# A change to a kernel

A Trainium2 kernel in raw Bass for eight cores. Each change is traced through the code before it is run; then its result is given, and at the end why.

## The inputs

From the reference program:

~~~python
D_MODEL = 1024
BATCH = 8
SEQ = 2048
DEPTH = 2
CHUNK = 64
N_MIXERS = 2
N_A = (DEPTH + 1) // 2
N_B = DEPTH // 2
GMLP_BLOCK = 128
D_GATE = 2 * D_MODEL
A_GROUPS = 8
A_GROUP_DIM = D_GATE // A_GROUPS
CONV_WIDTH = 3
D_FF = 4 * D_MODEL
LN_EPS = 1e-5
DEEPNORM_ALPHA = (2.0 * DEPTH) ** 0.25
DEEPNORM_BETA = (8.0 * DEPTH) ** -0.25
kernel_name = "hybrid_sgu_shortconv_deepnorm_trunk"
def setup_inputs(seed: int = 0) -> dict:
    key = jax.random.key(seed)
    ks = jax.random.split(key, 20)
    f32 = jnp.float32
    nrm = lambda k, shape, scale: jax.random.normal(k, shape, f32) * scale
    x = jax.random.normal(ks[0], (BATCH, SEQ, D_MODEL), f32)
    ln_g = 1.0 + nrm(ks[1], (DEPTH, 2, D_MODEL), 0.02)
    ln_b = nrm(ks[2], (DEPTH, 2, D_MODEL), 0.02)
    a_w_in = nrm(ks[3], (N_A, D_MODEL, 2 * D_GATE), D_MODEL ** -0.5)
    a_b_in = nrm(ks[4], (N_A, 2 * D_GATE), 0.02)
    a_v_g = 1.0 + nrm(ks[5], (N_A, D_GATE), 0.02)
    a_v_b = nrm(ks[6], (N_A, D_GATE), 0.02)
    a_w_s = nrm(ks[7], (N_A, A_GROUPS, GMLP_BLOCK, GMLP_BLOCK), GMLP_BLOCK ** -0.5)
    a_b_s = 1.0 + nrm(ks[8], (N_A, A_GROUPS, GMLP_BLOCK), 0.02)
    a_w_out = nrm(ks[9], (N_A, D_GATE, D_MODEL), DEEPNORM_BETA * D_GATE ** -0.5)
    a_b_out = nrm(ks[10], (N_A, D_MODEL), 0.02)
    b_w_in = nrm(ks[11], (N_B, D_MODEL, 3 * D_MODEL), D_MODEL ** -0.5)
    b_conv = nrm(ks[12], (N_B, CONV_WIDTH, D_MODEL), CONV_WIDTH ** -0.5)
    b_w_out = nrm(ks[13], (N_B, D_MODEL, D_MODEL), DEEPNORM_BETA * D_MODEL ** -0.5)
    mlp_w1 = nrm(ks[14], (DEPTH, D_MODEL, D_FF), D_MODEL ** -0.5)
    mlp_w2 = nrm(ks[15], (DEPTH, D_FF, D_MODEL), DEEPNORM_BETA * D_FF ** -0.5)
    return {"x": x, "ln_g": ln_g, "ln_b": ln_b,
            "a_w_in": a_w_in, "a_b_in": a_b_in, "a_v_g": a_v_g, "a_v_b": a_v_b,
            "a_w_s": a_w_s, "a_b_s": a_b_s, "a_w_out": a_w_out, "a_b_out": a_b_out,
            "b_w_in": b_w_in, "b_conv": b_conv, "b_w_out": b_w_out,
            "mlp_w1": mlp_w1, "mlp_w2": mlp_w2}
~~~

## The kernel

This version passes the check below. Parts that the changes do not touch are left out, as marked.

~~~python
from contextlib import ExitStack
import numpy as np
import concourse.bass as bass
import concourse.mybir as mybir
from concourse.bass_utils import run_bass_kernel_spmd
F32 = mybir.dt.float32
BF16 = mybir.dt.bfloat16
AF = mybir.ActivationFunctionType
ALU = mybir.AluOpType
D = 1024
SEQ = 2048
NB = 8
TH = 1024
NT = TH // 128
ALPHA = float((2.0 * 2) ** 0.25)
EPS = 1e-5
ENGINES = ("pe", "act", "dve", "pool", "sp")
GEMM = 0.2165
RATE = 0.27
LAT = {"pe": 0.30, "act": 0.28, "dve": 0.25, "pool": 0.30, "sp": 0.3}
WINDOW = 3
BACKLOG_URGENT = 6.0
BACKLOG_AHEAD = 1.0
URGENT = 20.0
PACE_FROM = 30.0
XT_TIME = 3.2
XT_YIELD = 9.0
class Op:
    __slots__ = ("eng", "fn", "is_dma", "stream", "idx", "eidx", "deps", "succ", "cost", "xfer", "table",
                 "waits", "signal", "sig_val", "dma_val", "lst", "fin", "known", "alts", "start", "held")
    def __init__(self, alts, is_dma, stream, xfer, table):
        self.alts = alts
        eng = min(alts, key=lambda e: alts[e][1])
        self.eng = eng
        self.fn, cost, _ = alts[eng]
        self.held = False
        self.is_dma = is_dma
        self.stream = stream
        self.cost = cost
        self.xfer = xfer
        self.table = table
# ... lines 42 to 47 left out
class Prog:
    def __init__(self):
        self.ops = []
        self.eng_ops = {e: [] for e in ENGINES}
        self.last_writer = {}
        self.readers = {}
        self.dma_streams = {}
        self.bank_busy = {}
    def add(self, eng, fn, reads=(), writes=(), is_dma=False, stream=None, cost=0.2, xfer=0.0, table=None, lock=None):
        if lock is None:
            lock = eng == "pool" and not is_dma
        return self.record({eng: (fn, cost, lock)}, reads, writes, is_dma, stream, xfer, table)
    def either(self, alts, reads=(), writes=()):
        return self.record({e: (fn, cost, lock) for e, fn, cost, lock in alts}, reads, writes, False, None, 0.0, None)
    def record(self, alts, reads, writes, is_dma, stream, xfer, table):
        op = Op(alts, is_dma, stream, xfer, table)
        eng = op.eng
# ... lines 65 to 77 left out
        def need(src, raw):
            if src is None or src is op:
                return
            prev = deps.get(src.idx)
            deps[src.idx] = (src, raw if prev is None else (prev[1] or raw))
# ... lines 83 to 89 left out
        for s_, _ in op.deps:
# ... lines 91 to 97 left out
    def delay(self, op):
        return op.cost + LAT[op.eng] + (op.xfer / RATE + 2.0 if op.is_dma else 0.0)
# ... lines 100 to 129 left out
        table = None
# ... lines 131 to 233 left out
    def finalize(self):
        self.schedule()
        known = {e: {} for e in ENGINES}
        for op in self.order:
# ... lines 238 to 249 left out
            for k, (v, src) in sorted(need.items(), key=lambda kv: -kv[1][1].fin):
# ... lines 251 to 256 left out
                if k[0] == "dma":
                    op.waits.append(("dma", src.stream, v))
                else:
                    src.signal = True
                    op.waits.append(("eng", src, None))
            op.known = dict(mine)
        for e in ENGINES:
# ... lines 264 to 269 left out
    def emit_engine(self, name, eng, sem_eng, sem_dma):
        for op in self.eng_ops[name]:
            for kind, a, b in op.waits:
                if kind == "dma":
                    eng.wait_ge(sem_dma[a], b)
                else:
                    eng.wait_ge(sem_eng[a.eng], a.sig_val)
            ins = op.fn(eng)
            if op.is_dma:
                ins.then_inc(sem_dma[op.stream], 16)
            elif op.signal:
                ins.then_inc(sem_eng[name], 1)
def _fblocks(w):
    K, N = w.shape
    nf = N // 128
    return np.ascontiguousarray(w.reshape(K // 128, 128, nf, 128).transpose(2, 1, 0, 3).reshape(nf, 128, (K // 128) * 128))
def _tblock(w, r0, nr, c0):
    nk = nr // 128
    return w[r0:r0 + nr, c0:c0 + 512].reshape(nk, 128, 512).transpose(1, 0, 2).reshape(128, nk * 512)
def prepare_weights(inp):
# ... lines 290 to 296 left out
    wsm = np.concatenate([_fblocks(a_w_in[:, :2048]), _fblocks(b_w_in[:, :1024]), _fblocks(w1[0]), _fblocks(w1[1])], axis=0)
# ... lines 298 to 301 left out
    for cb in range(2):
        big.append(_tblock(a_w_out, 0, 2048, cb * 512))
    for l in range(2):
        for fh in range(2):
            for cb in range(2):
                big.append(_tblock(w2[l], fh * 2048, 2048, cb * 512))
    big.append(np.concatenate([_tblock(b_w_out, 0, 1024, 0), _tblock(b_w_out, 0, 1024, 512)], axis=1))
    for i in (1, 2):
        big.append(np.concatenate([_tblock(b_w_in, 0, 1024, i * 1024), _tblock(b_w_in, 0, 1024, i * 1024 + 512)], axis=1))
    wbig = np.ascontiguousarray(np.stack(big, axis=0))
# ... lines 312 to 328 left out
    rows[11] = f(inp["a_b_s"])[0].reshape(1024)
    wsT = np.ascontiguousarray(f(inp["a_w_s"])[0].transpose(2, 0, 1).reshape(128, 1024))
    return {"wsm": wsm, "wbig": wbig, "cols": cols, "rows": rows, "wsT": wsT}
SM_BASE = {"a_u": 0, "b_in": 16, "w1_0": 24, "w1_1": 56}
BIG_BASE = {"a_v": 0, "a_out": 2, "w2_0": 4, "w2_1": 8, "b_out": 12, "b_in_c": 13, "b_in_h": 14}
NCOLS = 73
NSM = 7
O_DMA = (0, 1, 2, 3, 4, 5)
X_DMA = (0, 1, 2, 3, 4, 5, 6, 7)
B_DMA = (0, 1, 2)
M_DMA = (0, 1, 2, 3, 4, 5, 6, 7)
KEEP_O = 3
GROUPS = ((0, 2), (2, 2), (4, 2), (6, 2))
V_SPREAD = ((0, 0, 0, 0), (0, 0, 0, 0), (0, 0, 0, 2), (2, 2, 2, 2), (2, 2, 2, 2), (2, 2, 2, 2), (2, 2, 2, 2), (2, 2, 2, 2))
SPREAD = ((2, 2), (2, 2), (1, 2), (1, 2), (1, 2), (1, 2), (2, 1), (0, 0))
G0 = 7
A_ATOMS = [0, 2, 512, 514, 1024, 1026, 1028, 1536, 1540, 2048, 2052]
def A_(lo, hi):
    return [("A", a) for a, b in zip(A_ATOMS, A_ATOMS[1:]) if a < hi and b > lo]
def B_(i):
    return [("B", i, 0), ("B", i, 1)]
def X_(tt):
    return [("xres", tt, 0), ("xres", tt, 1)]
def build_nc(layers=(0, 1)):
    nc = bass.Bass("TRN2", target_bir_lowering=False)
    x_d = nc.dram_tensor("x", [SEQ, D], F32, kind="ExternalInput")
    wsm_d = nc.dram_tensor("wsm", [88, 128, 1024], F32, kind="ExternalInput")
    wbig_d = nc.dram_tensor("wbig", [15, 128, 8192], F32, kind="ExternalInput")
    cols_d = nc.dram_tensor("cols", [128, NCOLS], F32, kind="ExternalInput")
    rows_d = nc.dram_tensor("rows", [12, 1024], F32, kind="ExternalInput")
    wsT_d = nc.dram_tensor("wsT", [128, 1024], F32, kind="ExternalInput")
    out_d = nc.dram_tensor("out", [SEQ, D], F32, kind="ExternalOutput")
    x_ap = x_d.ap()
    out_ap = out_d.ap()
    wsm_ap = wsm_d.ap()
    wbig_ap = wbig_d.ap()
    def row_bc(r0, n, parts=128):
        return bass.AP(rows_d, r0, [[0, parts], [1, n]])
    es = ExitStack()
    with es:
        def sb(name, shape, dt):
            return es.enter_context(nc.sbuf_tensor(name, shape, dt))
        xres = sb("xres", [128, NT, D], F32)
        xT = sb("xT", [128, 8, TH], BF16)
        H = sb("H", [128, 16, TH], BF16)
        wbig = [sb(f"wbig{i}", [128, 16, 512], BF16) for i in range(4)]
        wsm = [sb(f"wsm{i}", [128, 8, 128], BF16) for i in range(NSM)]
        scrA = sb("scrA", [128, 2052], F32)
        scrB = [sb(f"scrB{i}", [128, 1024], F32) for i in range(2)]
        t1 = [sb(f"t1_{i}", [128, 512], F32) for i in range(2)]
        xball = sb("xball", [128, 3 * D], BF16)
        xb = ([xball[:, i * D:(i + 1) * D] for i in range(3)]
              + [scrB[i].bitcast(BF16)[:, j * D:(j + 1) * D] for i in range(2) for j in range(2)])
        xb_keys = [("xb", i) for i in range(3)] + [("B", i, j) for i in range(2) for j in range(2)]
        lnc = sb("lnc", [128, 2, D], F32)
# ... lines 384 to 387 left out
        ident = sb("ident", [128, 128], BF16)
        cols = sb("cols_sb", [128, NCOLS], F32)
        convst = sb("convst", [128, 8, 2], F32)
        st = [sb(f"st{i}", [128, 4, 6], F32) for i in range(2)]
        mv = [sb(f"mv{i}", [128, 2], F32) for i in range(2)]
        rs = [sb(f"rs{i}", [128, 1], F32) for i in range(2)]
# ... lines 394 to 396 left out
        psum = [es.enter_context(nc.psum_tensor(f"ps{i}", [128, 512], F32)) for i in range(8)]
        vn = ([xres[:, i, :].bitcast(BF16) for i in range(4)] + [s_.bitcast(BF16)[:] for s_ in scrB]
              + [xres[:, 4 + i, :].bitcast(BF16) for i in range(2)])
        vn_keys = [X_(i) for i in range(4)] + [B_(0), B_(1), X_(4), X_(5)]
        vraw = [scrA[:, 0:2048], xres[:, 6:8, :].rearrange("p a b -> p (a b)")]
        vraw_keys = [[A_(q * 512, (q + 1) * 512) for q in range(4)], [[("xres", 6 + q // 2, q % 2)] for q in range(4)]]
        P = Prog()
        state = {"bank": 0, "sm": 0, "big": 0, "t1": 0, "xb": 0, "stat": 0, "ost": 0, "t1s": 0, "csb": 0}
        pend_T = []
        todo_x = []
        def next_bank():
            b = state["bank"] % 8
            state["bank"] += 1
            assert not P.bank_busy.get(b, False)
            return b
        def use_sm(blk):
            slot = state["sm"] % NSM
            state["sm"] += 1
            P.add("pool", lambda e: e.dma_start(out=wsm[slot][:].rearrange("p a b -> p (a b)"), in_=wsm_ap[blk]),
                  writes=[("ws", slot)], is_dma=True, stream=("ws", slot), cost=0.55, xfer=0.52)
            return slot
        def use_big(blk):
            slot = state["big"] % 4
            state["big"] += 1
            for q in range(4):
                P.add("pool", lambda e, q=q: e.dma_start(
                    out=wbig[slot][:, 4 * q:4 * q + 4, :].rearrange("p a b -> p (a b)"),
                    in_=wbig_ap[blk][:, q * 2048:(q + 1) * 2048]),
                    writes=[("wb", slot, q)], is_dma=True, stream=("wb", slot, q), cost=0.55, xfer=1.05)
            return slot
        def load_x(h, tt, queue="sp"):
            r0 = (h * NT + tt) * 128
            P.add(queue, lambda e: e.dma_start(out=xres[:, tt, :], in_=x_ap[r0:r0 + 128, :]),
                  writes=X_(tt), is_dma=True, stream=("xr", tt, queue), cost=0.7, xfer=0.52)
        xb_plan = []
        def next_xb():
            if xb_plan:
                return xb_plan.pop(0)
            xs = state["xb"] % 3
            state["xb"] += 1
            return xs
        def cast_x(h, tt):
            xs = next_xb()
            assert all(x_ != xs for x_, _ in pend_T)
            if h == 1:
                r0 = (NT + tt) * 128
                P.add("pool", lambda e: e.dma_start(out=xb[xs], in_=x_ap[r0:r0 + 128, :]),
                      writes=[xb_keys[xs]], is_dma=True, stream=("xbl", xs), cost=0.55, xfer=0.52)
            else:
                P.add("dve", lambda e: e.tensor_copy(xb[xs], xres[:, tt, :]),
                      reads=X_(tt), writes=[xb_keys[xs]], cost=0.82)
            if h == 1 and tt in X_DMA:
                dma_T(xs, tt)
            else:
                pend_T.append((xs, tt))
        def dma_T(xs, tt):
            P.add("sp", lambda e: e.dma_start_transpose(out=xT[:, :, tt * 128:(tt + 1) * 128], in_=xb[xs]),
                  reads=[xb_keys[xs]], writes=[("xT", tt, 0), ("xT", tt, 1)], is_dma=True, stream=("xt", xs),
                  cost=0.7, xfer=0.8)
        def load_row(dst, key, r0, stream):
            P.add("sp", lambda e: e.dma_start(out=dst, in_=row_bc(r0, 1024)), writes=key, is_dma=True,
                  stream=stream, cost=0.4, xfer=0.8)
        def load_ln_consts(idx):
            load_row(lnc[:, 0, :], ["lnc_g"], idx * 1024, "lncg")
            load_row(lnc[:, 1, :], ["lnc_b"], (4 + idx) * 1024, "lncb")
        def flush_T(keep=0, upto=NT):
            while len(pend_T) > keep and pend_T[0][1] <= upto:
                xs, tt = pend_T.pop(0)
                bks = (next_bank(), next_bank())
                def tr(e, xs=xs, bks=bks):
                    ins = None
                    for c in range(8):
                        ins = e.matmul(psum[bks[c // 4]][:, (c % 4) * 128:(c % 4 + 1) * 128],
                                       xb[xs][:, c * 128:(c + 1) * 128], ident[:], start=True, stop=True)
                    return ins
                P.add("pe", tr, reads=[xb_keys[xs], "ident"], writes=[("ps", bks[0]), ("ps", bks[1])], cost=0.5)
                for q in range(2):
                    P.add("act", lambda e, q=q, tt=tt, bks=bks: e.activation(
                        out=xT[:, 4 * q:4 * q + 4, tt * 128:(tt + 1) * 128],
                        in_=psum[bks[q]][:].rearrange("p (c t) -> p c t", c=4), func=AF.Copy),
                        reads=[("ps", bks[q])], writes=[("xT", tt, q)], cost=0.6)
        def emit_ln(h, tt, mode, on_pe):
            z = xres[:, tt, :]
            zk = X_(tt)
            s = state["stat"] % 2
            state["stat"] += 1
            for i in range(2):
                P.add("dve", lambda e, i=i: e.bn_stats(st[s][:, i, :], z[:, i * 512:(i + 1) * 512]), reads=[zk[i]],
                      writes=[("st", s, i)], cost=0.65)
            P.add("dve", lambda e: e.bn_aggr(mv[s][:], st[s][:, 0:2, :]), reads=[("st", s, 0), ("st", s, 1)],
                  writes=[("mv", s)], cost=0.21)
            P.add("act", lambda e: e.activation(out=rs[s][:], in_=mv[s][:, 1:2], func=AF.Sqrt, bias=EPS),
                  reads=[("mv", s)], writes=[("rs", s)], cost=0.2, table="sqrt")
            P.add("dve", lambda e: e.reciprocal(rs[s][:], rs[s][:]), reads=[("rs", s)], writes=[("rs", s)], cost=0.17)
            out, ok = z, zk
            if mode == "final":
                o = state["ost"] % 2
                state["ost"] += 1
                out, ok = scrB[o][:], B_(o)
            P.add("dve", lambda e: e.scalar_tensor_tensor(out=z, in0=z, scalar=mv[s][:, 0:1], in1=lnc[:, 0, :],
                                                           op0=ALU.subtract, op1=ALU.mult),
                  reads=zk + [("mv", s), "lnc_g"], writes=zk, cost=1.22)
            P.add("dve", lambda e: e.scalar_tensor_tensor(out=out, in0=z, scalar=rs[s][:], in1=lnc[:, 1, :],
                                                           op0=ALU.mult, op1=ALU.add),
                  reads=zk + [("rs", s), "lnc_b"], writes=ok, cost=1.22)
            if mode == "final":
                r0 = (h * NT + tt) * 128
                P.add("sp", lambda e: e.dma_start(out=out_ap[r0:r0 + 128, :], in_=out), reads=ok, is_dma=True,
                      stream=("out", o), cost=0.4, xfer=0.52)
            else:
                xs = next_xb()
                assert all(x_ != xs for x_, _ in pend_T)
                P.either([("act", lambda e: e.activation(out=xb[xs], in_=z, func=AF.Copy), 1.06, False),
                          ("dve", lambda e: e.tensor_copy(xb[xs], z), 0.7, True)],
                         reads=zk, writes=[xb_keys[xs]])
                if on_pe:
                    pend_T.append((xs, tt))
                else:
                    dma_T(xs, tt)
        def gemm_F(slot, tb):
            bk = next_bank()
            if isinstance(slot, tuple):
                _, bs, dc = slot
                e0, c0 = (dc // 4) * 8, (dc % 4) * 128
                w = [wbig[bs][:, e0 + kc, c0:c0 + 128] for kc in range(8)]
                wk = [("wb", bs, e0 // 4), ("wb", bs, e0 // 4 + 1)]
            else:
                w = [wsm[slot][:, kc, :] for kc in range(8)]
                wk = [("ws", slot)]
            def mm(e):
                ins = None
                for kc in range(8):
                    ins = e.matmul(psum[bk][:], w[kc], xT[:, kc, tb * 512:(tb + 1) * 512],
                                   start=(kc == 0), stop=(kc == 7))
                return ins
            P.add("pe", mm, reads=wk + [("xT", tb * 4 + i, q) for i in range(4) for q in range(2)],
                  writes=[("ps", bk)], cost=8 * GEMM)
            return bk
        todo = []
        def bias_banks():
            bks = [next_bank() for _ in range(4)]
            def mm(e):
                ins = None
                for q in range(4):
                    ins = e.matmul(psum[bks[q]][:], ones_bf[32 * q:32 * q + 32, :], bhl[32 * q:32 * q + 32, :],
                                   start=True, stop=False)
                return ins
            P.add("pe", mm, reads=["bhl", "ones"], writes=[("ps", b) for b in bks], cost=0.35)
            return bks
        def gemm_T(tt, slot, ent0, nk, src, src_keys, opened=None, between=None):
            bk = next_bank() if opened is None else opened
            for g in range(0, nk, 8):
                def mm(e, g=g):
                    ins = None
                    for kc in range(g, min(g + 8, nk)):
                        ins = e.matmul(psum[bk][:], src[:, kc, tt * 128:(tt + 1) * 128],
                                       wbig[slot][:, ent0 + kc, :],
                                       start=(kc == 0 and opened is None), stop=(kc == nk - 1))
                    return ins
                rd = [("wb", slot, q) for q in range((ent0 + g) // 4, (ent0 + g + 7) // 4 + 1)]
                rd += src_keys(g, min(g + 8, nk))
                P.add("pe", mm, reads=rd, writes=[("ps", bk)], cost=8 * GEMM)
                if between is not None:
                    for _ in range(between[g // 8]):
                        if todo:
                            fn, args = todo.pop(0)
                            fn(*args)
            return bk
        def h_keys(tt):
            return lambda a, b: [("H", kc, tt) for kc in range(a, b)]
        def x_keys(tt):
            return lambda a, b: [("xT", tt, 0), ("xT", tt, 1)]
        def f_groups(n, g0):
            out = [list(range(g0))]
            while out[-1][-1] < n - 1:
                a = out[-1][-1] + 1
                out.append(list(range(a, min(a + 2, n))))
            return out
        def f_phase(blocks, evac):
            for gi, grp in enumerate(f_groups(len(blocks), G0)):
                slots = {i: use_sm(blocks[i]) for i in grp}
                for tb in range(2):
                    for k, i in enumerate(grp):
                        bk = gemm_F(slots[i], tb)
                        evac(i, tb, bk, gi == 0 and tb == 0)
                        if gi == 0 and tb == 0 and k in (1, 2, 3, 4):
                            flush_T(keep=max(0, len(pend_T) - 1))
                            if todo_x:
                                cast_x(0, todo_x.pop(0))
                    if gi == 0 and tb == 0:
                        flush_T()
        for tt in range(4):
            load_x(0, tt)
        P.add("sp", lambda e: e.dma_start(out=cols[:], in_=cols_d.ap()), writes=["cols"], is_dma=True, stream="c0",
              cost=0.4, xfer=0.04)
        for tt in range(4, NT):
            load_x(0, tt, "pool")
        P.add("dve", lambda e: e.memset(t1[0][:, 0:128], 1.0), writes=[("t1", 0)])
# ... lines 595 to 604 left out
        def init_layer0():
            P.add("pool", lambda e: e.dma_start(out=wsT[:].rearrange("p a b -> p (a b)"), in_=wsT_d.ap()),
                  writes=["wsT"], is_dma=True, stream="c1", cost=0.7, xfer=0.52)
            P.add("dve", lambda e: e.memset(wsT[64:128, :, 0:64], 0.0), reads=["wsT"], writes=["wsT"], cost=0.5)
            load_row(lnc[:, 1, :], ["lnc_b"], 11 * 1024, "lncb")
            row = scrA[:, 0:512]
            ak = A_(0, 512)
            P.add("dve", lambda e: e.memset(row, 0.0), writes=ak, cost=0.3)
            for q in range(4):
                P.add("sp", lambda e, q=q: e.dma_start(out=scrA[32 * q:32 * q + 2, 0:512],
                                                       in_=row_bc(9 * 1024 + q * 512, 512, parts=2)),
                      reads=ak, writes=[("bq", q)], is_dma=True, stream=f"c3{q}", cost=0.4, xfer=0.01)
            bq = [("bq", q) for q in range(4)]
            hi = scrB[1][:, 0:512]
            P.add("dve", lambda e: e.tensor_copy(bhl[:], row), reads=ak + bq, writes=["bhl"], cost=0.4)
            P.add("dve", lambda e: e.tensor_copy(hi, bhl[:]), reads=["bhl"], writes=B_(1), cost=0.4)
            P.add("dve", lambda e: e.tensor_tensor(row, row, hi, op=ALU.subtract),
                  reads=B_(1) + bq, writes=ak, cost=0.7)
            P.add("dve", lambda e: e.tensor_tensor(hi, hi, row, op=ALU.subtract), reads=ak, writes=B_(1), cost=0.7)
            P.add("dve", lambda e: e.scalar_tensor_tensor(out=bhl[:], in0=hi, scalar=sel[:], in1=row,
                                                          op0=ALU.mult, op1=ALU.add),
                  reads=B_(1) + ak + ["sel"], writes=["bhl"], cost=0.75)
        def init_bias2(g0):
            bk = next_bank()
            def mm(e):
                ins = None
                for i in range(4):
                    ins = e.matmul(psum[bk][:, i * 128:(i + 1) * 128], ones_bf[:], wsT[:, g0 + i, :],
                                   start=True, stop=True)
                return ins
            P.add("pe", mm, reads=["ones", "wsT"], writes=[("ps", bk)], cost=0.24)
            for i in range(4):
                g = g0 + i
                for c in (2 * g, 2 * g + 1):
                    P.add("dve", lambda e, g=g, i=i, c=c: e.scalar_tensor_tensor(
                        out=bias2[:, c, :], in0=psum[bk][:, i * 128:(i + 1) * 128], scalar=cols[:, 32 + c:33 + c],
                        in1=lnc[:, 1, g * 128:(g + 1) * 128], op0=ALU.mult, op1=ALU.add),
                        reads=[("ps", bk), "cols", "lnc_b"], writes=[("bias2", c)], cost=0.35)
        for h in range(2):
            for li, l in enumerate(layers):
                last_layer = (li == len(layers) - 1)
                if li == 0 and h == 0:
                    for tt in range(7):
                        cast_x(0, tt)
                        if tt < 4:
                            flush_T()
                    todo_x.append(7)
                if l == 0:
                    def evac_u(fc, tb, bk, early):
                        P.add("act", lambda e: e.activation(
                            out=H[:, fc, tb * 512:(tb + 1) * 512], in_=psum[bk][:], func=AF.Gelu,
                            bias=cols[:, fc:fc + 1]),
                            reads=[("ps", bk), "cols"], writes=[("H", fc, tb * 4 + i) for i in range(4)], cost=0.69,
                            table="gelu")
                    f_phase([SM_BASE["a_u"] + fc for fc in range(16)], evac_u)
                    if h == 0:
                        init_layer0()
                    vs = (use_big(BIG_BASE["a_v"]), use_big(BIG_BASE["a_v"] + 1))
                    os_ = (use_big(BIG_BASE["a_out"]), use_big(BIG_BASE["a_out"] + 1))
                    def v_cb(tt, cb, bank):
                        r, rk = vraw[tt % 2], vraw_keys[tt % 2]
                        bk = gemm_T(tt, vs[cb // 2], (cb % 2) * 8, 8, xT, x_keys(tt), opened=bank)
                        P.add("act", lambda e: e.activation(
                            out=r[:, cb * 512:(cb + 1) * 512], in_=psum[bk][:], func=AF.Gelu),
                            reads=[("ps", bk)], writes=rk[cb], cost=0.6, table="gelu")
                    def v_stat(tt):
# ... lines 671 to 688 left out
                    def v_norm(tt, s):
                        r, rk = vraw[tt % 2], vraw_keys[tt % 2]
                        P.either([("dve", lambda e: e.tensor_scalar(vn[tt], r, mv[s][:, 0:1], rs[s][:],
                                                                    op0=ALU.subtract, op1=ALU.mult), 1.35, True),
                                  ("act", lambda e: e.activation(out=vn[tt], in_=r, func=AF.Identity, scale=rs[s][:],
                                                                 bias=nm[s][:]), 2.1, False)],
                                 reads=sum(rk, []) + [("mv", s), ("rs", s), ("nm", s)], writes=vn_keys[tt])
                    def sgu(t0, n, c):
                        bk = next_bank()
                        w = n * 128
                        def mm(e):
                            ins = None
                            for i in range(n):
                                ins = e.matmul(psum[bk][:, i * 128:(i + 1) * 128],
                                               vn[t0 + i][:, c * 128:(c + 1) * 128],
                                               wsT[:, c // 2, :], start=True, stop=True)
                            return ins
# ... lines 706 to 723 left out
                        P.either([("pool", lambda e: e.tensor_tensor(hs, t, hs, op=ALU.mult), 0.12 + 0.00211 * w, True),
                                  ("dve", lambda e: e.tensor_tensor(hs, t, hs, op=ALU.mult), 0.07 + 0.00127 * w, True)],
                                 reads=tk + hk, writes=hk)
                    def out_cb(tt, cb, between):
                        bk = gemm_T(tt, os_[cb], 0, 16, H, h_keys(tt), between=between)
                        P.add("dve", lambda e: e.scalar_tensor_tensor(
                            out=xres[:, tt, cb * 512:(cb + 1) * 512], in0=xres[:, tt, cb * 512:(cb + 1) * 512],
                            scalar=ALPHA, in1=psum[bk][:], op0=ALU.mult, op1=ALU.add),
                            reads=[("ps", bk), ("xres", tt, cb)], writes=[("xres", tt, cb)], cost=0.69)
                    def out_ln(tt):
                        emit_ln(h, tt, "normal", tt not in O_DMA)
                        flush_T(keep=KEEP_O)
                    def step(n):
                        for _ in range(n):
                            if todo:
                                fn, args = todo.pop(0)
                                fn(*args)
                    ends = {t0 + n - 1: (t0, n) for t0, n in GROUPS}
                    for tt in range(NT):
# ... lines 743 to 751 left out
                        if tt in ends:
                            if tt == NT - 1:
                                last = ends[tt]
                            else:
                                todo.extend((sgu, ends[tt] + (c,)) for c in range(16))
                    def load_brow(dst, keys, stream):
                        load_row(dst, keys, 8 * 1024, stream)
                        P.add("act", lambda e: e.activation(out=dst, in_=dst, func=AF.Copy, scale=1.0 / ALPHA),
                              reads=keys, writes=keys, cost=1.06)
                    def load_res(tt, row, keys):
                        load_x(h, tt)
                        P.add("pool", lambda e: e.dma_start(out=xres[:, tt, :], in_=row, accum_op=ALU.add),
                              reads=X_(tt) + keys, writes=X_(tt), is_dma=True, stream=("xa", tt), cost=0.55, xfer=0.6)
# ... lines 765 to 780 left out
                else:
                    load_ln_consts(2)
                    ch = {"c": use_big(BIG_BASE["b_in_c"]), "h": use_big(BIG_BASE["b_in_h"])}
                    bo = use_big(BIG_BASE["b_out"])
                    def f_dc(dc, tb):
                        sb_ = use_sm(SM_BASE["b_in"] + dc)
                        hs = dc % 2
                        hb = hs * 1026
                        cs = state["csb"] % 2
                        state["csb"] += 1
                        lo = hb + 2
                        bc_ = gemm_F(("wb", ch["c"], dc), tb)
                        P.add("act", lambda e: e.activation(out=scrB[0][:, cs * 512:(cs + 1) * 512], in_=psum[bc_][:],
                                                            func=AF.Copy),
                              reads=[("ps", bc_)], writes=[("B", 0, cs)], cost=0.6)
                        if tb == 0 and h == 0:
                            P.add("dve", lambda e: e.memset(scrA[:, hb:hb + 2], 0.0), writes=A_(hb, hb + 2), cost=0.07)
                        else:
                            P.add("dve", lambda e: e.tensor_copy(scrA[:, hb:hb + 2], convst[:, dc, :]),
                                  reads=[("convst", dc)], writes=A_(hb, hb + 2), cost=0.17)
                        bh_ = gemm_F(("wb", ch["h"], dc), tb)
                        P.add("dve", lambda e: e.tensor_tensor(
                            scrA[:, lo:lo + 512], psum[bh_][:], scrB[0][:, cs * 512:(cs + 1) * 512], op=ALU.mult),
                            reads=[("ps", bh_), ("B", 0, cs)], writes=A_(lo, lo + 512), cost=0.69)
                        bb_ = gemm_F(sb_, tb)
                        if tb == 0 or h == 0:
                            P.add("dve", lambda e: e.tensor_copy(convst[:, dc, :], scrA[:, hb + 512:hb + 514]),
                                  reads=A_(hb + 512, hb + 514), writes=[("convst", dc)], cost=0.17)
                        P.add("act", lambda e: e.activation(
                            out=scrB[1][:, cs * 512:(cs + 1) * 512], in_=scrA[:, lo:lo + 512], func=AF.Identity,
                            scale=cols[:, 48 + 16 + dc:48 + 17 + dc]),
                            reads=A_(lo, lo + 512) + ["cols"], writes=[("B", 1, cs)], cost=0.72)
                        for k in (1, 0):
                            P.add("dve", lambda e, k=k: e.scalar_tensor_tensor(
                                out=scrB[1][:, cs * 512:(cs + 1) * 512],
                                in0=scrA[:, lo - 2 + k:lo - 2 + k + 512],
                                scalar=cols[:, 48 + k * 8 + dc:48 + k * 8 + dc + 1],
                                in1=scrB[1][:, cs * 512:(cs + 1) * 512],
                                op0=ALU.mult, op1=ALU.add),
                                reads=A_(lo - 2 + k, lo - 2 + k + 512) + ["cols", ("B", 1, cs)],
                                writes=[("B", 1, cs)], cost=0.75)
                        P.add("dve", lambda e: e.tensor_tensor(
                            H[:, dc, tb * 512:(tb + 1) * 512], psum[bb_][:],
                            scrB[1][:, cs * 512:(cs + 1) * 512], op=ALU.mult),
                            reads=[("ps", bb_), ("B", 1, cs)],
                            writes=[("H", dc, tb * 4 + i) for i in range(4)], cost=0.69)
                    def t_b(tt, mode):
                        for cb in range(2):
                            bk = gemm_T(tt, bo, cb * 8, 8, H, h_keys(tt))
                            P.add("dve", lambda e, tt=tt, cb=cb, bk=bk: e.scalar_tensor_tensor(
                                out=xres[:, tt, cb * 512:(cb + 1) * 512], in0=xres[:, tt, cb * 512:(cb + 1) * 512],
                                scalar=ALPHA, in1=psum[bk][:], op0=ALU.mult, op1=ALU.add),
                                reads=[("ps", bk), ("xres", tt, cb)], writes=[("xres", tt, cb)], cost=0.69)
                        emit_ln(h, tt, mode, tt not in B_DMA)
                        flush_T(keep=2)
                    for tb in range(2):
                        for dc in range(8):
                            f_dc(dc, tb)
                            if tb == 0:
                                if pend_T:
                                    flush_T(keep=len(pend_T) - 1)
                            elif dc % 2 == 1:
                                t_b(dc // 2, "normal")
                    for tt in range(4, NT):
                        t_b(tt, "normal")
                load_ln_consts(l * 2 + 1)
                for fh in range(2):
                    def evac_h(fc, tb, bk, early):
                        ts = state["t1"] % 2
                        state["t1"] += 1
                        tk = [("t1", ts), ("t1h", ts)]
                        P.add("act", lambda e: e.activation(out=t1[ts][:], in_=psum[bk][:], func=AF.Relu),
                              reads=[("ps", bk)], writes=tk, cost=0.6)
                        hk = [("H", fc, tb * 4 + i) for i in range(4)]
                        hs = H[:, fc, tb * 512:(tb + 1) * 512]
                        P.either([("act", lambda e: e.activation(out=hs, in_=t1[ts][:], func=AF.Square), 0.63, False),
                                  ("dve", lambda e: e.tensor_tensor(hs, t1[ts][:], t1[ts][:], op=ALU.mult), 0.69,
                                   False)], reads=tk, writes=hk)
                    f_phase([SM_BASE[f"w1_{l}"] + fh * 16 + fc for fc in range(16)], evac_h)
                    s01 = (use_big(BIG_BASE[f"w2_{l}"] + fh * 2), use_big(BIG_BASE[f"w2_{l}"] + fh * 2 + 1))
                    for tt in range(NT):
                        for cb in range(2):
                            bk = gemm_T(tt, s01[cb], 0, 16, H, h_keys(tt))
                            sl = slice(cb * 512, (cb + 1) * 512)
                            if fh == 0:
                                P.add("dve", lambda e, tt=tt, sl=sl, bk=bk: e.scalar_tensor_tensor(
                                    out=xres[:, tt, sl], in0=xres[:, tt, sl],
                                    scalar=ALPHA, in1=psum[bk][:], op0=ALU.mult, op1=ALU.add),
                                    reads=[("ps", bk), ("xres", tt, cb)], writes=[("xres", tt, cb)], cost=0.69)
                            else:
                                P.add("dve", lambda e, tt=tt, sl=sl, bk=bk: e.tensor_tensor(
                                    xres[:, tt, sl], xres[:, tt, sl], psum[bk][:], op=ALU.add),
                                    reads=[("ps", bk), ("xres", tt, cb)], writes=[("xres", tt, cb)], cost=0.69)
                        if fh == 1:
                            emit_ln(h, tt, "final" if last_layer else "normal", tt not in M_DMA)
                            if last_layer and h == 0:
                                cast_x(1, tt)
                            flush_T(upto=tt - 2)
        flush_T()
        P.finalize()
        streams = list(P.dma_streams.keys())
        sem_eng = {e: es.enter_context(nc.semaphore(f"s_{e}")) for e in ENGINES}
        sem_dma = {s_: es.enter_context(nc.semaphore("d_" + "_".join(str(t) for t in (s_ if isinstance(s_, tuple) else (s_,)))))
# ... lines 884 to 886 left out
        def _(e):
            P.emit_engine("pe", e, sem_eng, sem_dma)
        @block.scalar
        def _(e):
            P.emit_engine("act", e, sem_eng, sem_dma)
        @block.vector
        def _(e):
            P.emit_engine("dve", e, sem_eng, sem_dma)
        @block.gpsimd
        def _(e):
            P.emit_engine("pool", e, sem_eng, sem_dma)
        @block.sync
        def _(e):
            P.emit_engine("sp", e, sem_eng, sem_dma)
            for s_ in streams:
                if isinstance(s_, tuple) and s_[0] == "out":
                    e.wait_ge(sem_dma[s_], 16 * P.dma_streams[s_])
    return nc
_NC_CACHE = {}
def _get_nc(layers):
    if layers not in _NC_CACHE:
        _NC_CACHE[layers] = build_nc(layers)
    return _NC_CACHE[layers]
def _run(layers, x, wts):
    nc = _get_nc(layers)
    in_maps = []
    for b in range(NB):
        m = {"x": np.ascontiguousarray(x[b])}
        m.update(wts)
        in_maps.append(m)
    res = run_bass_kernel_spmd(nc, in_maps, core_ids=list(range(NB)))
    return np.stack([np.asarray(r["out"]) for r in res.results], axis=0)
FUSED = True
def kernel(**inputs):
    x = np.asarray(inputs["x"], dtype=np.float32)
    wts = prepare_weights(inputs)
    if FUSED:
        out = _run((0, 1), x, wts)
    else:
        mid = _run((0,), x, wts)
        out = _run((1,), mid, wts)
    return out.astype(np.float32)
~~~

## The check

Each version is built for the chip and then run in the instruction-level simulator with its race detector on. The run must end, and the outputs must be finite and agree with the reference within bounds. A version can fail by a data race, a semaphore race, a deadlock, NaN or inf, wrong values, a read of memory that it has not written, or a refusal by the build. The simulator fills memory that was never written with NaN and refuses most reads of bytes that still belong to an earlier tile. The race detector takes semaphore waits and drains, with what follows from them, as order. Queue order serves between TensorE's matmuls and transposes, except in the row-tile case below; on another engine it does not order a compute instruction's write after an earlier compute instruction's read, whatever the distance. It also counts as data races, when nothing orders them, two engines on one PSUM bank and 32-partition quadrant, reads included; two matmuls from different row tiles of one tiling mode into one bank and quadrant; and two Pool instructions in which different Q7 cores both read or both write the same 16 partitions, the cores being counted from each operand's start partition. A wait on an engine's compute instruction covers its earlier compute instructions. Most reads of SBUF or PSUM bytes last written under another tensor's name are refused, padding included.

## Change 1, to the kernel above

~~~diff
--- before.py
+++ after.py
@@ -332,7 +332,7 @@
 SM_BASE = {"a_u": 0, "b_in": 16, "w1_0": 24, "w1_1": 56}
 BIG_BASE = {"a_v": 0, "a_out": 2, "w2_0": 4, "w2_1": 8, "b_out": 12, "b_in_c": 13, "b_in_h": 14}
 NCOLS = 73
-NSM = 7
+NSM = 8
 O_DMA = (0, 1, 2, 3, 4, 5)
 X_DMA = (0, 1, 2, 3, 4, 5, 6, 7)
 B_DMA = (0, 1, 2)
@@ -341,7 +341,8 @@
 GROUPS = ((0, 2), (2, 2), (4, 2), (6, 2))
 V_SPREAD = ((0, 0, 0, 0), (0, 0, 0, 0), (0, 0, 0, 2), (2, 2, 2, 2), (2, 2, 2, 2), (2, 2, 2, 2), (2, 2, 2, 2), (2, 2, 2, 2))
 SPREAD = ((2, 2), (2, 2), (1, 2), (1, 2), (1, 2), (1, 2), (2, 1), (0, 0))
-G0 = 7
+G0 = 8
+G_START = 7
 A_ATOMS = [0, 2, 512, 514, 1024, 1026, 1028, 1536, 1540, 2048, 2052]
 def A_(lo, hi):
     return [("A", a) for a, b in zip(A_ATOMS, A_ATOMS[1:]) if a < hi and b > lo]
@@ -403,7 +404,6 @@
         P = Prog()
         state = {"bank": 0, "sm": 0, "big": 0, "t1": 0, "xb": 0, "stat": 0, "ost": 0, "t1s": 0, "csb": 0}
         pend_T = []
-        todo_x = []
         def next_bank():
             b = state["bank"] % 8
             state["bank"] += 1
@@ -459,22 +459,23 @@
         def load_ln_consts(idx):
             load_row(lnc[:, 0, :], ["lnc_g"], idx * 1024, "lncg")
             load_row(lnc[:, 1, :], ["lnc_b"], (4 + idx) * 1024, "lncb")
+        def do_T(xs, tt, bks):
+            def tr(e):
+                ins = None
+                for c in range(8):
+                    ins = e.matmul(psum[bks[c // 4]][:, (c % 4) * 128:(c % 4 + 1) * 128],
+                                   xb[xs][:, c * 128:(c + 1) * 128], ident[:], start=True, stop=True)
+                return ins
+            P.add("pe", tr, reads=[xb_keys[xs], "ident"], writes=[("ps", bks[0]), ("ps", bks[1])], cost=0.5)
+            for q in range(2):
+                P.add("act", lambda e, q=q: e.activation(
+                    out=xT[:, 4 * q:4 * q + 4, tt * 128:(tt + 1) * 128],
+                    in_=psum[bks[q]][:].rearrange("p (c t) -> p c t", c=4), func=AF.Copy),
+                    reads=[("ps", bks[q])], writes=[("xT", tt, q)], cost=0.6)
         def flush_T(keep=0, upto=NT):
             while len(pend_T) > keep and pend_T[0][1] <= upto:
                 xs, tt = pend_T.pop(0)
-                bks = (next_bank(), next_bank())
-                def tr(e, xs=xs, bks=bks):
-                    ins = None
-                    for c in range(8):
-                        ins = e.matmul(psum[bks[c // 4]][:, (c % 4) * 128:(c % 4 + 1) * 128],
-                                       xb[xs][:, c * 128:(c + 1) * 128], ident[:], start=True, stop=True)
-                    return ins
-                P.add("pe", tr, reads=[xb_keys[xs], "ident"], writes=[("ps", bks[0]), ("ps", bks[1])], cost=0.5)
-                for q in range(2):
-                    P.add("act", lambda e, q=q, tt=tt, bks=bks: e.activation(
-                        out=xT[:, 4 * q:4 * q + 4, tt * 128:(tt + 1) * 128],
-                        in_=psum[bks[q]][:].rearrange("p (c t) -> p c t", c=4), func=AF.Copy),
-                        reads=[("ps", bks[q])], writes=[("xT", tt, q)], cost=0.6)
+                do_T(xs, tt, (next_bank(), next_bank()))
         def emit_ln(h, tt, mode, on_pe):
             z = xres[:, tt, :]
             zk = X_(tt)
@@ -513,6 +514,48 @@
                     pend_T.append((xs, tt))
                 else:
                     dma_T(xs, tt)
+        def end_columns(tt, slot):
+            bk = next_bank()
+            for c0 in (0, 256):
+                def mm(e, c0=c0):
+                    ins = None
+                    for kc in range(16):
+                        ins = e.matmul(psum[bk][:, c0:c0 + 256], H[:, kc, tt * 128:(tt + 1) * 128],
+                                       wbig[slot][:, kc, c0:c0 + 256], start=(kc == 0), stop=(kc == 15))
+                    return ins
+                P.add("pe", mm, reads=[("wb", slot, q) for q in range(4)] + [("H", kc, tt) for kc in range(16)],
+                      writes=[("ps", bk)] if c0 == 0 else [("psb", bk)], cost=8 * GEMM)
+                z = xres[:, tt, 512 + c0:768 + c0]
+                P.add("dve", lambda e, z=z, c0=c0: e.tensor_tensor(z, z, psum[bk][:, c0:c0 + 256], op=ALU.add),
+                      reads=[("ps", bk) if c0 == 0 else ("psb", bk)], writes=[("xe", c0)], cost=0.4)
+        def end_ln(tt):
+            z = xres[:, tt, :]
+            s = state["stat"] % 2
+            state["stat"] += 1
+            keys = [("xres", tt, 0), ("xres", tt, 0), ("xe", 0), ("xe", 256)]
+            for i in range(4):
+                P.add("dve", lambda e, i=i: e.bn_stats(st[s][:, i, :], z[:, i * 256:(i + 1) * 256]), reads=[keys[i]],
+                      writes=[("st", s, i)], cost=0.35)
+            P.add("dve", lambda e: e.bn_aggr(mv[s][:], st[s][:]), reads=[("st", s, q) for q in range(4)],
+                  writes=[("mv", s)], cost=0.27)
+            P.add("act", lambda e: e.activation(out=rs[s][:], in_=mv[s][:, 1:2], func=AF.Sqrt, bias=EPS),
+                  reads=[("mv", s)], writes=[("rs", s)], cost=0.2, table="sqrt")
+            P.add("dve", lambda e: e.reciprocal(rs[s][:], rs[s][:]), reads=[("rs", s)], writes=[("rs", s)], cost=0.17)
+            o = state["ost"] % 2
+            r0 = (NT + tt) * 128
+            zk = [[("xres", tt, 0)], [("xe", 0), ("xe", 256)]]
+            for q in range(2):
+                P.add("dve", lambda e, q=q: e.scalar_tensor_tensor(
+                    out=z[:, q * 512:(q + 1) * 512], in0=z[:, q * 512:(q + 1) * 512], scalar=mv[s][:, 0:1],
+                    in1=lnc[:, 0, q * 512:(q + 1) * 512], op0=ALU.subtract, op1=ALU.mult),
+                    reads=[("mv", s), "lnc_g"], writes=zk[q], cost=0.69)
+            for q in range(2):
+                cl = slice(q * 512, (q + 1) * 512)
+                P.add("dve", lambda e, cl=cl: e.scalar_tensor_tensor(
+                    out=scrB[o][:, cl], in0=z[:, cl], scalar=rs[s][:], in1=lnc[:, 1, cl], op0=ALU.mult, op1=ALU.add),
+                    reads=zk[q] + [("rs", s), "lnc_b"], writes=[("B", o, q)], cost=0.69)
+                P.add("sp", lambda e, cl=cl: e.dma_start(out=out_ap[r0:r0 + 128, cl], in_=scrB[o][:, cl]),
+                      reads=[("B", o, q)], is_dma=True, stream=("out", 2 + q), cost=0.4, xfer=0.26)
         def gemm_F(slot, tb):
             bk = next_bank()
             if isinstance(slot, tuple):
@@ -572,19 +615,85 @@
                 a = out[-1][-1] + 1
                 out.append(list(range(a, min(a + 2, n))))
             return out
-        def f_phase(blocks, evac):
+        def f_phase(blocks, evac, meanwhile=()):
             for gi, grp in enumerate(f_groups(len(blocks), G0)):
                 slots = {i: use_sm(blocks[i]) for i in grp}
                 for tb in range(2):
+                    opened = {}
+                    if gi == 0 and tb == 1:
+                        for i in grp[:2]:
+                            opened[i] = next_bank()
+                            part_F(slots[i], opened[i], 512, 896)
+                        flush_T()
                     for k, i in enumerate(grp):
-                        bk = gemm_F(slots[i], tb)
+                        if i in opened:
+                            bk = opened[i]
+                            part_F(slots[i], bk, 896, 1024)
+                        else:
+                            bk = gemm_F(slots[i], tb)
                         evac(i, tb, bk, gi == 0 and tb == 0)
-                        if gi == 0 and tb == 0 and k in (1, 2, 3, 4):
-                            flush_T(keep=max(0, len(pend_T) - 1))
-                            if todo_x:
-                                cast_x(0, todo_x.pop(0))
+                        if gi == 0 and tb == 0:
+                            if k < len(meanwhile):
+                                meanwhile[k]()
+                            elif k - len(meanwhile) < 4 and k > 0:
+                                flush_T(keep=max(0, len(pend_T) - 1))
                     if gi == 0 and tb == 0:
-                        flush_T()
+                        flush_T(keep=1)
+        def part_F(slot, bk, c0, c1):
+            b0 = c0 // 512 * 512
+            def mm(e):
+                ins = None
+                for kc in range(8):
+                    ins = e.matmul(psum[bk][:, c0 - b0:c1 - b0], wsm[slot][:, kc, :], xT[:, kc, c0:c1],
+                                   start=(kc == 0), stop=(kc == 7))
+                return ins
+            P.add("pe", mm, reads=[("ws", slot)] + [("xT", i, q) for i in range(c0 // 128, c1 // 128) for q in range(2)],
+                  writes=[("ps", bk)], cost=8 * (c1 - c0) / 512 * GEMM + 0.02)
+        def f_start(blocks, evac):
+            groups = f_groups(len(blocks), G_START)
+            slots = {i: use_sm(blocks[i]) for i in groups[0]}
+            def transpose(bks=None):
+                xs, tt = pend_T.pop(0)
+                do_T(xs, tt, bks or (next_bank(), next_bank()))
+            for tt in range(3):
+                cast_x(0, tt)
+                transpose()
+            early = [next_bank(), next_bank(), next_bank()]
+            cast_x(0, 3)
+            for c0, c1 in ((0, 256), (256, 384)):
+                for i in range(2):
+                    part_F(slots[i], early[i], c0, c1)
+            transpose()
+            part_F(slots[2], early[2], 0, 384)
+            for i in groups[0]:
+                if i < 3:
+                    part_F(slots[i], early[i], 384, 512)
+                    evac(i, 0, early[i], True)
+                else:
+                    if i == 4:
+                        cast_x(0, 4)
+                        cast_x(0, 5)
+                        tb = (next_bank(), next_bank())
+                        transpose(tb)
+                    evac(i, 0, gemm_F(slots[i], 0), True)
+            cast_x(0, 6)
+            transpose(tb)
+            cast_x(0, 7)
+            fb = [next_bank() for _ in groups[0]]
+            for tt in range(4, NT):
+                for k, i in enumerate(groups[0]):
+                    part_F(slots[i], fb[k], tt * 128, tt * 128 + 128)
+                    if tt == NT - 1:
+                        evac(i, 1, fb[k], True)
+                    if k == 1 and pend_T and tt > 4:
+                        transpose(tb)
+                if tt == 4:
+                    transpose(tb)
+            for grp in groups[1:]:
+                sl = {i: use_sm(blocks[i]) for i in grp}
+                for t_ in range(2):
+                    for i in grp:
+                        evac(i, t_, gemm_F(sl[i], t_), False)
         for tt in range(4):
             load_x(0, tt)
         P.add("sp", lambda e: e.dma_start(out=cols[:], in_=cols_d.ap()), writes=["cols"], is_dma=True, stream="c0",
@@ -643,12 +752,7 @@
         for h in range(2):
             for li, l in enumerate(layers):
                 last_layer = (li == len(layers) - 1)
-                if li == 0 and h == 0:
-                    for tt in range(7):
-                        cast_x(0, tt)
-                        if tt < 4:
-                            flush_T()
-                    todo_x.append(7)
+                meanwhile = ()
                 if l == 0:
                     def evac_u(fc, tb, bk, early):
                         P.add("act", lambda e: e.activation(
@@ -656,7 +760,7 @@
                             bias=cols[:, fc:fc + 1]),
                             reads=[("ps", bk), "cols"], writes=[("H", fc, tb * 4 + i) for i in range(4)], cost=0.69,
                             table="gelu")
-                    f_phase([SM_BASE["a_u"] + fc for fc in range(16)], evac_u)
+                    (f_start if h == 0 else f_phase)([SM_BASE["a_u"] + fc for fc in range(16)], evac_u)
                     if h == 0:
                         init_layer0()
                     vs = (use_big(BIG_BASE["a_v"]), use_big(BIG_BASE["a_v"] + 1))
@@ -841,9 +945,9 @@
                                     flush_T(keep=len(pend_T) - 1)
                             elif dc % 2 == 1:
                                 t_b(dc // 2, "normal")
-                    for tt in range(4, NT):
+                    for tt in range(4, 6):
                         t_b(tt, "normal")
-                load_ln_consts(l * 2 + 1)
+                    meanwhile = [lambda: t_b(6, "normal"), lambda: t_b(7, "normal")]
                 for fh in range(2):
                     def evac_h(fc, tb, bk, early):
                         ts = state["t1"] % 2
@@ -856,10 +960,17 @@
                         P.either([("act", lambda e: e.activation(out=hs, in_=t1[ts][:], func=AF.Square), 0.63, False),
                                   ("dve", lambda e: e.tensor_tensor(hs, t1[ts][:], t1[ts][:], op=ALU.mult), 0.69,
                                    False)], reads=tk, writes=hk)
-                    f_phase([SM_BASE[f"w1_{l}"] + fh * 16 + fc for fc in range(16)], evac_h)
+                    f_phase([SM_BASE[f"w1_{l}"] + fh * 16 + fc for fc in range(16)], evac_h, meanwhile)
+                    meanwhile = ()
+                    if fh == 0:
+                        load_ln_consts(l * 2 + 1)
                     s01 = (use_big(BIG_BASE[f"w2_{l}"] + fh * 2), use_big(BIG_BASE[f"w2_{l}"] + fh * 2 + 1))
                     for tt in range(NT):
+                        ending = fh == 1 and last_layer and h == 1 and tt == NT - 1
                         for cb in range(2):
+                            if ending and cb == 1:
+                                end_columns(tt, s01[1])
+                                continue
                             bk = gemm_T(tt, s01[cb], 0, 16, H, h_keys(tt))
                             sl = slice(cb * 512, (cb + 1) * 512)
                             if fh == 0:
@@ -872,7 +983,10 @@
                                     xres[:, tt, sl], xres[:, tt, sl], psum[bk][:], op=ALU.add),
                                     reads=[("ps", bk), ("xres", tt, cb)], writes=[("xres", tt, cb)], cost=0.69)
                         if fh == 1:
-                            emit_ln(h, tt, "final" if last_layer else "normal", tt not in M_DMA)
+                            if ending:
+                                end_ln(tt)
+                            else:
+                                emit_ln(h, tt, "final" if last_layer else "normal", tt not in M_DMA)
                             if last_layer and h == 0:
                                 cast_x(1, tt)
                             flush_T(upto=tt - 2)
~~~

### Trace

1. Hunks in order.
- `NSM = 8`: one more `wsm` tile of 2048 bytes per partition and one more stream `("ws", 7)`.
- `G0 = 8`, `G_START = 7`: group sizes.
- `todo_x` goes. `do_T` takes its two PSUM banks as an argument.
- `end_columns` and `end_ln` are new: PSUM bank `bk` in two 256-column halves, keys `("ps", bk)` and `("psb", bk)`, keys `("xe", 0)` and `("xe", 256)`, and streams `("out", 2)` and `("out", 3)`.
- `f_phase` gains `opened`, `part_F` and `meanwhile`.
- `f_start` replaces the first projection when `h == 0`.
- The last two `t_b` calls move into the next `f_phase`; `load_ln_consts(l * 2 + 1)` moves behind the `fh == 0` phase.
- The last tile's second column block goes to `end_columns`, and its norm to `end_ln`.

2. Slots and space. `use_sm` computes its slot modulo `NSM` and keys it `("ws", slot)`, so groups of 7 or 8 fit eight slots. Growth is 2048 bytes per partition. Several allocations are in the left-out lines, so no total can be formed.

3. `xb` slots in `f_start`. With three slots, tiles 0, 1 and 2 take 0, 1 and 2, each popped at once. Tile 3 takes 0, and is popped before tiles 4 and 5 take 1 and 2. `transpose(tb)` pops tile 4, tile 6 takes 0 while only tile 5 pends, tile 5 is popped, and tile 7 takes 1 while only tile 6 pends. The assertion `all(x_ != xs ...)` holds on each trip.

4. Banks in `f_start`, counted from a start value of 0 (an earlier call would only shift everything).
- Tiles 0, 1 and 2: 0,1; 2,3; 4,5.
- `early`: 6, 7, 8.
- Tile 3: 9, 10.
- `gemm_F` for i = 3: 11.
- `tb`: 12, 13.
- `gemm_F` for i = 4, 5, 6: 14, 15, 16.
- `fb`: 17 to 23.

Modulo 8, `tb` is (4, 5) and `fb` is 1, 2, 3, 4, 5, 6, 7. Question: can `tb` be used while `fb` holds partial results? Seven banks plus two is nine, so overlap exists whatever the start value.

5. Follow it. At tt = 4, `part_F(slots[i], fb[k], 512, 640)` writes columns 0:128 of each `fb` bank. Pending then are tiles 6 and 7. After the loop, `if tt == 4: transpose(tb)` writes all 512 columns of banks 4 and 5, which are `fb[3]` and `fb[4]`. At tt = 5, k = 1, tile 7 goes into the same two banks. Then k = 3 and 4 write only columns 128:256, and tt = 6 and 7 write 256:512. `evac(i, 1, fb[k], True)` at tt = 7 reads the whole bank. For fc = 3 and 4, tokens 512 to 639, it applies Gelu to transposed x instead of the projection. All of these accesses use keys `("ps", 4)` and `("ps", 5)`, so this is ordered but wrong: 256 of 2048 `u` channels for one token tile. It is a finite value fault.

6. `early` banks: columns 0:256, 256:384 and 384:512 are each a complete K chain with `start=(kc == 0)`. The Trainium skill's PSUM page says a first matmul clears written bits, not data, over the bank. Finished columns need no further accumulation, so their sums survive. The same holds for 512:896 followed by 896:1024 in `f_phase`.

7. `f_phase` with tb = 1: `flush_T(keep=1)` leaves at most the last tile. `part_F(..., 512, 896)` reads xT tiles 4, 5 and 6, already recorded. `flush_T()` then records tile 7, should it still pend, before `part_F(..., 896, 1024)`. The two opened banks and any two transpose banks are consecutive `next_bank` results, hence distinct.

8. `meanwhile`: after k = 0, `t_b(6)` reads H tile 6; after k = 1, `t_b(7)` reads tile 7. `evac_h` at tb = 0 writes tiles 0 to 3 only. The next `use_big` and the moved constant load are recorded after both, so `bo` and `lnc` index 2 are intact. This closes.

9. `end_columns`, on the final tile. For c0 = 0, sixteen matmuls write `psum[bk][:, 0:256]` under `("ps", bk)`, and VectorE's add reads those columns under that key. For c0 = 256, sixteen matmuls write `psum[bk][:, 256:512]` with `writes=... [("psb", bk)]`, reading only `wb` and `H` keys. What makes the second chain wait for the first add? Its keys share nothing with that add, which reads `("ps", bk)` and writes `("xe", 0)`. The second chain's operands were loaded long before. The TensorE queue orders the chains against each other, but not against VectorE.

10. Hence the first add becomes ready when chain one completes, which is exactly when chain two writes the same physical bank on all four quadrants. The PSUM page of the Trainium skill says disjoint columns do not help: two engines on one bank and quadrant collide. The check counts it too. An escape would need VectorE to issue the second add first, its wait on chain two then covering both. `schedule` is left out, but the first add is recorded first and ready about 8 * GEMM earlier. `record` is also partly left out; no printed line maps `psb` onto `ps`.

11. The residual in `end_columns` is under new `xe` keys, not `("xres", 7, 1)`. The previous writer is the VectorE update of the `fh == 0` pass, a whole feed-forward half earlier. VectorE has recorded read-after-write dependencies on its own norm chains in between, and a wait on an engine's compute instruction covers its earlier compute instructions. No fault is found there.

12. `end_ln`: the four `bn_stats` read `("xres", 7, 0)` and both `xe` keys; `bn_aggr` reads all four `st` keys. The subtract step omits `zk` from its reads but needs `mv`, which follows every `bn_stats`. Output halves use `("B", o, q)`, and the closing loop waits for every stream whose first element is `"out"`, so 2 and 3 are covered.

13. Weighing. Two faults stand. The overlap of `tb` with `fb` follows from the count of nine banks in eight and gives wrong numbers, seen only when outputs are compared. The split bank in `end_columns` is an unordered TensorE write and VectorE read in one bank and quadrant, reported by the detector during the run, before any comparison. It rests on the natural order of the two adds. The forecast is a data race on the PSUM bank at the last tile, with wrong values behind it should the detector stay silent.

Verdict before the run: it fails with a data race (chance of passing: 3 in 100).

### Result

The version failed with a data race.

~~~text
PsumBankConflict: PSUM bank conflict (core 0): DVE READ(ps7) and the earlier PE WRITE(ps7) both use PSUM bank 7, partitions 0-31, and nothing orders them: the earlier instruction is PE instruction #7528 and engine DVE is only synchronized with PE instructions through #7512.
Prior Instruction I-8494 :  PE Matmult out=[dt.float32@ps7_set+256:[[512, 128], [1, 256]]] in=[dt.bfloat16@wbig1_set+7936:[[8192, 128], [1, 256]], dt.bfloat16@H_set+16256:[[16384, 128], [1, 128]]] start_tensor_calc=False stop_tensor_calc=True tile_size=(128, 128) tile_position=(0, 0)  update:S[s_pe]++1
Current Instruction I-12573 : DVE TensorTensor out=[dt.float32@xres_set+7680:[[8192, 128], [1, 256]]] in=[dt.float32@xres_set+7680:[[8192, 128], [1, 256]], dt.float32@ps7_set:[[512, 128], [1, 256]]] op=AluOpType.add  update:S[s_dve]++1
~~~

## Trying a fix

Steps 9 and 10 found it: the DVE add reads ps7 columns 0:256 while PE's ps7+256 chain runs, with DVE synchronized only through #7512 of #7528. Each half needs its own bank and key. Step 5's nine-bank overlap needs six `fb` plus fresh `tb`.

~~~diff
--- before.py
+++ after.py
@@ -343,5 +343,5 @@
 SPREAD = ((2, 2), (2, 2), (1, 2), (1, 2), (1, 2), (1, 2), (2, 1), (0, 0))
 G0 = 8
-G_START = 7
+G_START = 6
 A_ATOMS = [0, 2, 512, 514, 1024, 1026, 1028, 1536, 1540, 2048, 2052]
 def A_(lo, hi):
@@ -516,7 +516,7 @@
                     dma_T(xs, tt)
         def end_columns(tt, slot):
-            bk = next_bank()
             for c0 in (0, 256):
-                def mm(e, c0=c0):
+                bk = next_bank()
+                def mm(e, c0=c0, bk=bk):
                     ins = None
                     for kc in range(16):
@@ -525,8 +525,8 @@
                     return ins
                 P.add("pe", mm, reads=[("wb", slot, q) for q in range(4)] + [("H", kc, tt) for kc in range(16)],
-                      writes=[("ps", bk)] if c0 == 0 else [("psb", bk)], cost=8 * GEMM)
+                      writes=[("ps", bk)], cost=8 * GEMM)
                 z = xres[:, tt, 512 + c0:768 + c0]
-                P.add("dve", lambda e, z=z, c0=c0: e.tensor_tensor(z, z, psum[bk][:, c0:c0 + 256], op=ALU.add),
-                      reads=[("ps", bk) if c0 == 0 else ("psb", bk)], writes=[("xe", c0)], cost=0.4)
+                P.add("dve", lambda e, z=z, c0=c0, bk=bk: e.tensor_tensor(z, z, psum[bk][:, c0:c0 + 256], op=ALU.add),
+                      reads=[("ps", bk)], writes=[("xe", c0)], cost=0.4)
         def end_ln(tt):
             z = xres[:, tt, :]
@@ -677,4 +677,5 @@
                         transpose(tb)
                     evac(i, 0, gemm_F(slots[i], 0), True)
+            tb = (next_bank(), next_bank())
             cast_x(0, 6)
             transpose(tb)
~~~

The last two chains now use consecutive, different banks under ordinary `ps` keys, so neither add meets the other chain. In `f_start`, two fresh `tb` banks and six `fb` banks are eight consecutive results, all distinct, which removes the overwrite. Groups of six then pairs still cover sixteen blocks within eight slots. No memory is added. The remaining risk is the left-out scheduler, the `bank_busy` assertion in `next_bank`, or a fault hidden so far. Chance of passing: 87 in 100.

The patched version passed the check.

The run confirms the two mends together; neither was tested alone, and the patched version was not run on a chip. The patch cures the bank conflict and keeps the halves' overlap. It gives up the seventh block in the opening group. "Each half needs its own bank and key" is too strong: the key `("ps", bk)` on both chains of one bank would order them too, at the cost of that overlap. "Needs six `fb` plus fresh `tb`" is also too strong: recording the transposes of tiles 6 and 7 before the first `fb` write would remove the overwrite with seven blocks, at the cost of interleaving them.

## Why change 1 failed

Two engines on one PSUM bank and quadrant collide even at disjoint columns: the check counts it, and the Trainium skill's PSUM page states it. Before the change, `gemm_T` filled the whole bank under one key, and one add read it.

A chip would be harmed too (not run): the page gives `PSUM_COLLISION`, status 1004 and mostly wrong data for colliding readers, and the add becomes ready as chain two begins.

The trace in hindsight. The forecast was right. Steps 9 and 10 decided it: different keys, one physical bank, add released after chain one. The message settles step 10's doubt about `schedule` and `record`, left out in part: nothing ordered the add against chain two.

Step 6 is false in a detail: "columns 0:256, 256:384 and 384:512 are each a complete K chain" holds for `early[0]` and `early[1]`; `early[2]` gets 0:384, then 384:512. Its conclusion stands.

The second fault, steps 4 and 5, recounts correctly, but no run showed its wrong values. In the patched version the fresh `tb` is 16 and 17, and `fb` is 18 to 23: modulo 8, banks 0 and 1 against 2 to 7. Step 2 formed no total; the simulator run shows that the build accepted the space.

To carry over. When a change splits one PSUM bank's columns into separately keyed halves so that an evacuation overlaps the next matmul chain, check that the first half's reader and the second half's writer are ordered, by a shared key or otherwise, or use different banks; disjoint columns do not suffice on trn2.
